# A change to a kernel

A Trainium2 kernel in Tile. Each change is traced through the code before it is run; then its result is given, and at the end why.

## The inputs

From the reference program:

~~~python
D_MODEL = 2048
BATCH = 1
SEQ = 256
DEPTH = 1
D_CONV = D_MODEL // 2
CONV_WIDTH = 3
N_HEADS = 16
N_KV_HEADS = 4
HEAD_DIM = 64
D_ATTN = N_HEADS * HEAD_DIM
D_KV = N_KV_HEADS * HEAD_DIM
WINDOW = 128
BLOCK = 128
ROPE_THETA = 10000.0
N_BRANCH = 2
D_FF = 5632
EPS = 1e-6
SPLIT_SIZES = (D_CONV, D_CONV, D_CONV, D_ATTN, D_KV, D_KV, D_MODEL, D_MODEL)
SPLIT_POINTS = tuple(int(p) for p in np.cumsum(SPLIT_SIZES)[:-1])
D_IN_PROJ = int(sum(SPLIT_SIZES))
kernel_name = "hybrid_gated_shortconv_swa_convffn"
_drawn_inputs = setup_inputs
def setup_inputs(seed: int = 0) -> dict:
    key = jax.random.key(seed)
    ks = jax.random.split(key, 16)
    f32 = jnp.float32
    def nrm(k, shape, fan_in):
        return jax.random.normal(k, shape, f32) * (fan_in ** -0.5)
    x = jax.random.normal(ks[0], (BATCH, SEQ, D_MODEL), f32)
    return {
        "x": x,
        "norm_mix_g": 1.0 + 0.02 * jax.random.normal(ks[1], (DEPTH, D_MODEL), f32),
        "w_in": nrm(ks[2], (DEPTH, D_MODEL, D_IN_PROJ), D_MODEL),
        "b_gate": 0.02 * jax.random.normal(ks[3], (DEPTH, N_BRANCH * D_MODEL), f32),
        "conv_a_w": nrm(ks[4], (DEPTH, CONV_WIDTH, D_CONV), CONV_WIDTH),
        "w_out_a": nrm(ks[5], (DEPTH, D_CONV, D_MODEL), D_CONV),
        "sink_logits": 0.5 * jax.random.normal(ks[6], (DEPTH, N_HEADS), f32),
        "w_o_attn": nrm(ks[7], (DEPTH, D_ATTN, D_MODEL), D_ATTN),
        "w_mix_out": nrm(ks[8], (DEPTH, D_MODEL, D_MODEL), D_MODEL),
        "norm_ffn_g": 1.0 + 0.02 * jax.random.normal(ks[9], (DEPTH, D_MODEL), f32),
        "ffn_w_up": nrm(ks[10], (DEPTH, D_MODEL, 2 * D_FF), D_MODEL),
        "ffn_conv_w": nrm(ks[11], (DEPTH, CONV_WIDTH, 2 * D_FF), CONV_WIDTH),
        "ffn_conv_b": 0.02 * jax.random.normal(ks[12], (DEPTH, 2 * D_FF), f32),
        "ffn_w_down": nrm(ks[13], (DEPTH, D_FF, D_MODEL), D_FF),
        "norm_final_g": 1.0 + 0.02 * jax.random.normal(ks[14], (D_MODEL,), f32),
    }
def setup_inputs(seed=0):
    import zlib
    import numpy as np
    out = dict(_drawn_inputs(seed))
    spreads = {}
    factors = {'norm_mix_g': 2.88,
     'b_gate': 8.0,
     'sink_logits': 64.0,
     'norm_ffn_g': 12.908,
     'ffn_conv_b': 13.439,
     'norm_final_g': 7.759}
    for name, (base, spread) in spreads.items():
        noise = np.random.default_rng([zlib.crc32(name.encode()), seed]).standard_normal(out[name].shape)
        drawn = base * np.exp(spread * noise) if base else spread * noise
        out[name] = __import__('jax').numpy.asarray(drawn.astype(out[name].dtype))
    for name, factor in factors.items():
        out[name] = (out[name] * factor).astype(out[name].dtype)
    return out
~~~

## The kernel

This version passes the check below. Parts that the changes do not touch are left out, as marked.

~~~python
from contextlib import ExitStack
import concourse.bass as bass
import concourse.tile as tile
from concourse import mybir
from concourse._compat import with_exitstack
F32 = mybir.dt.float32
F32R = mybir.dt.float32r
AF = mybir.ActivationFunctionType
ALU = mybir.AluOpType
AX = mybir.AxisListType
PSUM = bass.MemoryType.PSUM
P = 128
D = 2048
T = 256
KT = D // P
D_CONV = 1024
HEADS = 16
HD = 64
D_FF = 5632
FT = D_FF // P
EPS = 1e-6
# ... lines 22 to 27 stand in the diff
V_BGATE = V_GFIN + KT
V_CONVA = V_BGATE + 2 * KT
V_FCW = V_CONVA + 3 * 8
V_FCB = V_FCW + 3 * 2 * FT
V_SINK = V_FCB + 2 * FT
V_END = V_SINK + HEADS
C_COS = 0
C_SIN = C_COS + T
C_MASK = C_SIN + T
C_ID = C_MASK + T
# ... lines 38 to 44 stand in the diff
    wpool = ctx.enter_context(tc.tile_pool(name="wpool", bufs=4))
    spool = ctx.enter_context(tc.tile_pool(name="spool", bufs=2))
    lin = ctx.enter_context(tc.tile_pool(name="lin", bufs=3, space=PSUM))
# ... lines 48 to 58 stand in the diff
        return a.rearrange("p (s h t) -> p h s t", s=2, h=2)
    box = {}
    def lazy(key, make):
        if key not in box:
            box[key] = make()
        return box[key]
    due, active = [], []
    now, count = [0], [0]
    def at(n, fn):
        due.append((n, count[0], fn))
        count[0] += 1
    def later(n, fn):
        at(now[0] + n, fn)
    def begin(fn, *args):
        g = fn(*args)
        if hasattr(g, "send") and next(g, 0) != 0:
            active.append(g)
    def step():
        for g in list(active):
            if next(g, 0) == 0:
                active.remove(g)
    def finish():
        while active:
            step()
    def run_due():
        step()
        while True:
            ready = sorted(d for d in due if d[0] <= now[0])
            if not ready:
                return
            due.remove(ready[0])
            begin(ready[0][2])
    FETCH, HI, LO = 6, 3, 2
    TURNS, BEHIND = (1, 5, 9, 15), {"s": (1, 5), "ptp": (1, 5), "av": (1, 4)}
    pairs = [0]
    order = {"due": None, "turned": set()}
# ... lines 95 to 100 stand in the diff
            n = jobs[0][1]
            if wide:
                for k in range(n):
                    chunks.append((None, [(job, k) for job in jobs], wide))
                continue
# ... lines 106 to 115 stand in the diff
            if pre is not None:
# ... lines 117 to 130 stand in the diff
                his[c] = wpool.tile([P, CH, P], F32R, tag="whi", name="whi")
            for a, b in pieces(c):
                nc.scalar.copy(his[c][:, a:b, :], raws[c](a, b))
            if pre is not None:
                pre(2, c)
        def low(c):
            _, blocks, pre = chunks[c]
            if pre is not None:
                pre(3, c)
            los[c] = wpool.tile([P, CH, P], F32R, tag="wlo", name="wlo", bufs=3)
            raw = raws.pop(c)
            for a, b in pieces(c):
                nc.vector.tensor_tensor(los[c][:, a:b, :], raw(a, b), his[c][:, a:b, :], op=ALU.subtract)
        nxt = 0
        for c, (_, blocks, _) in enumerate(chunks):
            while nxt <= c + FETCH:
                for fn, i in ((fetch, nxt), (high, nxt - FETCH + HI), (low, nxt - FETCH + LO)):
                    if 0 <= i < len(chunks):
                        fn(i)
                nxt += 1
# ... lines 151 to 164 stand in the diff
                assert half or not turned or k
                pairs[0] += 1
                both = by_half(ps)[:, 0] if half else ps
                moving = by_half(a)[:, 0] if half else a
                products = [
                    lambda: nc.tensor.matmul(both, hi[:, i, :], moving, start=k == 0, stop=last and turned),
                    lambda: nc.tensor.matmul(
                        ps[:, 0:T], lo[:, i, :], a[:, 0:T], start=False, stop=last and not turned
                    ),
                ]
                for product in reversed(products) if turned else products:
                    product()
                if last:
                    ended.append(job)
            now[0] += 1
            run_due()
            for job in ended:
                begin(job[3], banks.pop(id(job)))
        finish()
    def split(dst, src):
        nc.scalar.copy(dst[:, 0:T], src)
        yield 1
        nc.vector.tensor_tensor(dst[:, T : 2 * T], src, dst[:, 0:T], op=ALU.subtract)
    def gsplit_hi(dst, src, g):
        nc.scalar.mul(dst[:, 0:T], src, g)
# ... lines 190 to 204 stand in the diff
            nc.tensor.matmul(acc, ones, a, start=i == 0, stop=i == len(parts) - 1)
# ... lines 206 to 216 stand in the diff
    def new_r(name):
        rr["r"] = cpool.tile([P, T], F32, tag="r", name=name)
        return rr["r"]
    def conv3(dst, src, w0, w1, w2, bias):
        if bias is None:
            nc.scalar.mul(dst, src, w1)
        else:
            nc.scalar.activation(dst, src, AF.Identity, bias=bias, scale=w1)
        yield 1
        nc.vector.scalar_tensor_tensor(dst[:, 1:T], src[:, 0 : T - 1], w0, dst[:, 1:T], op0=ALU.mult, op1=ALU.add)
        nc.vector.scalar_tensor_tensor(
            dst[:, 0 : T - 1], src[:, 1:T], w2, dst[:, 0 : T - 1], op0=ALU.mult, op1=ALU.add
        )
    def sumsq(k, src, acc):
        sq = spool.tile([P, T], F32, tag="sq", name="sq") if k else acc
        nc.gpsimd.tensor_tensor(sq, src, src, op=ALU.mult)
        if k:
# ... lines 234 to 241 stand in the diff
    nc.vector.memset(ones, 1.0 / D)
    nc.vector.memset(eps, EPS)
    xs = cpool.tile([P, KT, 2 * T], F32R, tag="A", name="xs")
    warm = aps.tile([P, 2 * T], F32, tag="tp", name="warm")
    for _ in range(11):
        nc.tensor.matmul(warm, wm[:, 0:P], wm, start=True, stop=True)
    sq1 = cpool.tile([P, KT, T], F32, tag="B", name="sq1")
    xk = {}
    def by_block(a):
        return a.rearrange("p (b t) -> p b t", t=P)
    def pre_x(stage, k):
        if stage == 0:
            if k == 0:
                nc.sync.dma_start(hd, head[:, :HEAD])
                nc.scalar.dma_start(hb, by_block(head[:, HEAD:]))
                first = by_block(hd[:, KT:])
                xk[0], xk[1] = first[:, 0:2, :], hb[:, 4:6, :]
                return lambda a, b: first[:, 2 + a : 2 + b, :] if b <= 2 else hb[:, a - 2 : b - 2, :]
            raw = wpool.tile([P, CH, P], F32, tag="raw", name="raw", bufs=5)
            x0 = 2 if k == 1 else 0
            nc.sync.dma_start(raw[:, x0:, :], wide[k, :, x0:, :])
            if k > 1:
                xk[k] = raw[:, 0:2, :]
            if k == KT - 1:
                nc.sync.dma_start(ct, cst)
                nc.sync.dma_start(vt, vec)
            return lambda a, b: raw[:, 2 + a : 2 + b, :]
        g, hi, lo = hd[:, k : k + 1], by_block(xs[:, k, 0:T]), by_block(xs[:, k, T : 2 * T])
        if stage == 1:
            if k >= 3:
                nc.scalar.mul(hi, xk[k], g)
        elif stage == 2:
            for i in (k - 1, k)[0 if k else 1 : 2 if k == KT - 1 else 1]:
                nc.scalar.square(by_block(sq1[:, i, :]), xk[i])
        else:
            if k < 3:
                nc.vector.tensor_scalar(hi, xk[k], g, None, op0=ALU.mult)
            nc.vector.scalar_tensor_tensor(lo, xk.pop(k), g, hi, op0=ALU.mult, op1=ALU.subtract)
            q = {9: 4, 13: 8}.get(k)
            if q is not None:
                nc.vector.tensor_tensor(sq1[:, 0:4, :], sq1[:, 0:4, :], sq1[:, q : q + 4, :], op=ALU.add)
        return None
    cs = {}
    def r1():
        nc.vector.tensor_tensor(sq1[:, 0:4, :], sq1[:, 0:4, :], sq1[:, 12:16, :], op=ALU.add)
        for n in (2, 1):
# ... lines 288 to 294 stand in the diff
        nc.vector.tensor_scalar(nsink, vt[:, V_SINK : V_SINK + HEADS], -1.0, None, op0=ALU.mult)
# ... lines 296 to 303 stand in the diff
    kl = p1.tile([P, 2, 2, T], F32R, tag="kl", name="kl")
    vtok = p1.tile([P, 2, T], F32, tag="vtok", name="vtok")
    def rope(raw):
        yield 1
        rot = p1.tile([P, 2, T], F32, tag="rot", name="rot")
        rcos = p1.tile([P, 2, T], F32, tag="rcos", name="rcos")
        for s, d in ((32, 0), (0, 32), (96, 64), (64, 96)):
            nc.sync.dma_start(rot[d : d + 32], raw[s : s + 32])
        for i in range(2):
            nc.vector.tensor_tensor(rcos[:, i, :], raw[:, i, :], cs["cos"], op=ALU.mult)
        yield 1
        yield 1
        two = p1.tile([P, 2, 2, T], F32, tag="two", name="two")
        for i in range(2):
            nc.vector.tensor_tensor(rot[:, i, :], rot[:, i, :], cs["sin"], op=ALU.mult)
        nc.vector.tensor_tensor(rcos, rcos, rot, op=ALU.add)
        yield 1
        for e in range(2):
            for d in range(2):
                nc.sync.dma_start(two[64 * d : 64 * d + 64, e], rcos[64 * e : 64 * e + 64])
        yield 1
        yield 1
        return two
    def rope_k(raw):
        two = yield from rope(raw)
        nc.scalar.copy(kh, two)
        yield 1
        nc.vector.tensor_tensor(kl, two, kh, op=ALU.subtract)
    def rope_q(raw, t):
        two = yield from rope(raw)
        q = qs[:, t // 2]
        nc.scalar.copy(q, two)
        yield 1
        for e in range(2):
            h = slice(64 - 64 * e, 128 - 64 * e)
            nc.vector.tensor_tensor(q[h, e], two[h, e], q[h, e], op=ALU.subtract)
    def epi_qk(i, ps):
        if i % 2 == 0:
            box["qk"] = p1.tile([P, 2, T], F32, tag="qkraw", name="qkraw", bufs=2)
        raw = box["qk"]
        yield from total(ps, raw[:, i % 2, :])
        if i == 1:
            yield from rope_k(raw)
        elif i % 2 == 1:
            yield from rope_q(raw, i - 3)
    def epi_v(i, ps):
        v = p1.tile([P, T], F32, tag="vraw", name="vraw", bufs=2)
        yield from scaled(ps, v)
        for _ in range(3 + 3 * i):
            yield 1
        tp = aps.tile([P, 2, T], F32, tag="tp", name="vtp")
        for b in range(2):
            nc.tensor.transpose(tp[:, b, 0:P], v[:, b * P : (b + 1) * P], ident)
        yield 1
        nc.scalar.copy(vtok[:, :, i * P : (i + 1) * P], tp[:, :, 0:P])
    probs = {}
    mask = ct[:, C_MASK : C_MASK + T]
    def att_scores(t, e):
        kv = t // 4
        sc = aps.tile([P, 2, T], F32, tag=f"s{e}", name=f"s{e}")
        for n in range(2):
            q = qs[:, t // 2, e, t % 2, n * P : (n + 1) * P]
            nc.tensor.matmul(sc[:, n, :], q, kh[:, e, kv, :], start=True, stop=False)
            nc.tensor.matmul(sc[:, n, :], q, kl[:, e, kv, :], start=False, stop=True)
        h = PAIRS[t][e]
        sink, ns = col(V_SINK + h), nsink[:, h : h + 1]
        flat = sc.rearrange("p n t -> p (n t)")
        nc.vector.tensor_tensor(flat[:, P : 3 * P], flat[:, P : 3 * P], mask, op=ALU.add)
        st = p1.tile([P, 8], F32, tag="st", name="st", bufs=4)
        mx, nm, den, es = (st[:, 2 * i : 2 * i + 2] for i in range(4))
        nc.vector.tensor_reduce(mx, sc, axis=AX.X, op=ALU.max, negate=True)
        nc.vector.tensor_scalar(nm, mx, HD**-0.5, ns, op0=ALU.mult, op1=ALU.min)
        yield 1
        p = p1.tile([P, 2, T], F32, tag="p", name="p", bufs=3)
        for n in range(2):
            nc.scalar.activation(
                p[:, n, :], sc[:, n, :], AF.Exp, bias=nm[:, n : n + 1], scale=HD**-0.5, accum_out=den[:, n : n + 1]
            )
        nc.scalar.activation(es, nm, AF.Exp, bias=sink)
        yield 1
        nc.vector.tensor_tensor(den, den, es, op=ALU.add)
# ... lines 385 to 388 left out
    def att_turn(t, e):
        p = probs.pop((t, e))
        tp = aps.tile([P, 2, T], F32, tag=("tp", "tp2")[e], name="ptp")
        for b in range(2):
            for n in range(2):
                nc.tensor.transpose(tp[:, b, n * P : (n + 1) * P], p[:, n, b * P : (b + 1) * P], ident)
        yield 1
        pT = p1.tile([P, 2, T], F32, tag="pT", name="pT", bufs=2)
        nc.scalar.copy(pT, tp)
        probs[t, e] = pT
    def att_out(t):
        kv = t // 4
        o = aps.tile([P, 2 * T], F32, tag="av", name="av")
        pT = [probs.pop((t, e)) for e in range(2)]
        for b in range(2):
            for e in range(2):
                v0 = 128 * kv + 64 * e
                nc.tensor.matmul(
                    o[64 * e : 64 * e + 64, 0:T], vtok[:, b, v0 : v0 + HD], pT[e][:, b, :], start=b == 0, stop=b == 1
                )
        yield 1
        yield from split(box["B"][:, 8 + t, :], o[:, 0:T])
    conv = {}
    def epi_conv(j, what, ps):
        z = p1.tile([P, T], F32, tag="cvz", name=f"cv{what}", bufs=4)
        conv[what] = z
        yield from scaled(ps, z)
        if what == "v":
            u = conv["c"]
            nc.vector.tensor_tensor(u, u, z, op=ALU.mult)
            yield 1
            y = p1.tile([P, T], F32, tag="cvz", name="cvy", bufs=4)
            conv["y"] = y
            yield from conv3(y, u, col(V_CONVA + j), col(V_CONVA + 8 + j), col(V_CONVA + 16 + j), None)
        elif what == "b":
            y = conv["y"]
            nc.vector.tensor_tensor(y, y, z, op=ALU.mult)
            yield 1
            yield from split(box["B"][:, j, :], y)
    xr = lambda k: xs[:, k, :]
    def start_b():
        box["B"] = cpool.tile([P, 16, 2 * T], F32R, tag="B", name="ya_att")
    def after(n, epi):
        def go(ps):
            for _ in range(n):
                yield 1
            yield from epi(ps)
        return go
    def qk(i):
        return lambda ps: epi_qk(i, ps)
    def cv(j, what):
        return lambda ps: epi_conv(j, what, ps)
    first = [
        (None, KT, xr, qk(0)),
        (None, KT, xr, qk(1)),
        (None, KT, xr, after(1, lambda ps: epi_v(0, ps))),
        (None, KT, xr, after(1, lambda ps: epi_v(1, ps))),
        (None, KT, xr, after(2, cv(0, "c"))),
        (None, KT, xr, after(3, cv(0, "v"))),
    ]
    assert len(first) == WIDE
    for job, tag in zip(first[2:], ("tp2", "s0", "s1", "av")):
        bank_tags[id(job)] = tag
    at(4, turns)
    at(14, r1)
    groups = [(None, first, pre_x)]
    def single(w, n, rhs, epi, size=CH):
        return (size, [(w, n, rhs, epi)], None)
    rest = [qk(2 + i) for i in range(8)] + [cv(0, "b")] + [cv(j, what) for j in range(1, 8) for what in "cvb"]
    for i, epi in enumerate(rest):
        groups.append(single(w_in[i], KT, xr, epi))
    at(20, start_b)
    for i in range(4):
        at(40 + 4 * i, lambda i=i: nc.sync.dma_start(x[:, 4 * i : 4 * i + 4, :], xT[:, 4 * i : 4 * i + 4, :]))
    for t in range(10):
        def block(t=t):
            if t > 1:
                begin(att_out, t - 2)
            for e in range(2):
                if 0 < t < 9:
                    begin(att_turn, t - 1, e)
            for e in range(2):
                if t < 8:
                    begin(att_scores, t, e)
# ... lines 473 to 506 stand in the diff
        if m == KT - 1:
# ... lines 508 to 541 stand in the diff
        if which == 0:
            yield 1
            s = p2.tile([P, T], F32, tag="sg", name="sg", bufs=2)
            half[i] = s
            nc.scalar.activation(s, y, AF.Sigmoid)
            yield 1
            nc.vector.tensor_tensor(s, s, y, op=ALU.mult)
        else:
            s = half.pop(i)
            nc.vector.tensor_tensor(s, s, y, op=ALU.mult)
            yield 1
            yield from split(act(i), s)
    def epi_dn(m, ps):
        yield 1
        if m == 0:
# ... lines 557 to 564 stand in the diff
        m, H = KT - 1, T // 2
        acc, hi = box["acc3"], box["last"]
        more = lin.tile([P, 2 * T], F32, tag="ps", name="more")[:, 0:T]
        def second(a, b):
            for k in range(a, b):
                nc.tensor.matmul(more, hi[:, k, :], by_half(act(k))[:, 1], start=k == 1, stop=k == FT - 1)
        def cols(half):
            return slice(half * H, half * H + H)
        def add(half, part):
            h = x[:, m, cols(half)]
            nc.vector.tensor_tensor(h, h, part, op=ALU.add)
        sums = [aps.tile([P, 2 * T], F32, tag=tag, name="nps")[:, 0:H] for tag in ("tp", "av")]
        rs = [aps.tile([P, 2 * T], F32, tag=tag, name="r3")[:, 0:H] for tag in ("s0", "s1")]
        r = new_r("r3")
        ys = {}
        def sum_before(half):
            nc.tensor.matmul(sums[half], ones, acc[:, cols(half)], start=True, stop=False)
        def norm(half):
            h = x[:, m, cols(half)]
# ... lines 584 to 597 stand in the diff
                nc.vector.scalar_tensor_tensor(dst, t, 1.5, r0, op0=ALU.add, op1=ALU.mult)
                yield 1
        def scale(half, a, b, eng, queue):
            if (half, a // CH) not in ys:
                ys[half, a // CH] = wpool.tile([P, CH, P], F32, tag="raw", name="y", bufs=5)
            y = ys[half, a // CH][:, a % CH : a % CH + b - a, :]
            by = rs[half] if eng is nc.vector else r[:, cols(half)]
            eng.tensor_tensor(y, x[:, a:b, cols(half)], by.unsqueeze(1).to_broadcast([P, b - a, H]), op=ALU.mult)
            queue.dma_start(out[half, :, a:b, :], y)
        add(0, by_half(ps)[:, 0, 0])
        add(0, by_half(ps)[:, 0, 1])
        second(1, 16)
        sum_before(0)
        for _ in norm(0):
            pass
        sum_before(1)
        second(16, FT)
        for i in range(2):
            add(1, by_half(ps)[:, 1, i])
        scale(0, 8, 12, nc.gpsimd, nc.sync)
        for a, b in ((0, 4), (4, 8)):
            scale(0, a, b, nc.vector, nc.sync)
        for i in range(2):
            add(1, more[:, i * H : i * H + H])
        scale(0, 12, 16, nc.vector, nc.sync)
        n = norm(1)
        next(n)
        scale(1, 0, 2, nc.vector, nc.sync)
        scale(1, 2, 4, nc.vector, nc.scalar)
        next(n)
# ... lines 628 to 641 stand in the diff
    import numpy as np
    half = HD // 2
    inv = np.float32(THETA) ** (-np.arange(half, dtype=np.float32) / np.float32(half))
    ang = (np.arange(T, dtype=np.float32)[:, None] * inv[None, :]).astype(np.float32).astype(np.float64)
    p = np.arange(P)
    c = np.zeros((P, C_END), np.float32)
    c[:, C_COS : C_COS + T] = np.cos(ang).T[p % half]
    sign = np.where(p % HD < half, -1.0, 1.0)[:, None]
    c[:, C_SIN : C_SIN + T] = sign * np.sin(ang).T[p % half]
    q, k = p[:, None], np.arange(P)[None, :]
    c[:, C_MASK : C_MASK + P] = np.where(k + P - q <= WINDOW, 0.0, -1e30)
    c[:, C_MASK + P : C_MASK + T] = np.where(q + P - k <= WINDOW, 0.0, -1e30)
    c[:, C_ID : C_ID + P] = np.eye(P)
    return c
def _layout(a):
    import numpy as np
# ... lines 658 to 663 stand in the diff
    cv, dc = 3 * D_CONV, D_CONV
    q0, k0, v0, g0 = cv, cv + 1024, cv + 1280, cv + 1536
    heads = [h for pair in PAIRS for h in pair]
    wide_order = list(range(k0, k0 + 256)) + list(range(v0, v0 + 256))
    wide_order += list(range(dc, dc + P)) + list(range(2 * dc, 2 * dc + P))
    order = []
    for h in heads:
        order += range(q0 + HD * h, q0 + HD * (h + 1))
    order += range(0, P)
# ... lines 673 to 679 stand in the diff
    att = [HD * h + d for h in heads for d in range(HD)]
    f32 = np.float32
    x = a["x"][0].T.reshape(KT, P, T).transpose(1, 0, 2)
    vec = np.concatenate(
        [
            cols(a["norm_ffn_g"][0]),
            cols(a["norm_final_g"]),
            cols(a["b_gate"][0]),
            cols(a["conv_a_w"][0]),
            cols(a["ffn_conv_w"][0]),
            cols(a["ffn_conv_b"][0]),
            np.broadcast_to(a["sink_logits"][0], (P, HEADS)),
        ],
        axis=1,
    )
    wide = np.concatenate([x.transpose(1, 0, 2), w[:, wide_order].reshape(KT, P, WIDE * P)], axis=2)
    return {
        "head": np.concatenate([cols(a["norm_mix_g"][0]), wide[0], wide[1, :, : 2 * P]], axis=1),
# ... lines 698 to 708 stand in the diff
def kernel(**inputs):
    import numpy as _np
    import concourse.bacc as _bacc
    import concourse.tile as _tile
    from concourse.bass_utils import run_bass_kernel_spmd as _run
    nc = _bacc.Bacc("TRN2", target_bir_lowering=False, num_devices=1)
    arrays, args = {}, []
    for name, a in _layout({k: _np.asarray(v) for k, v in inputs.items()}).items():
        arrays[f"in_{name}_dram"] = a
        args.append(nc.dram_tensor(f"in_{name}_dram", a.shape, F32, kind="ExternalInput").ap())
    args.append(nc.dram_tensor("out_0_dram", (2, P, KT, T // 2), F32, kind="ExternalOutput").ap())
    with _tile.TileContext(nc) as tc:
        hybrid_block_kernel(tc, *args)
    r = _run(nc, [arrays], core_ids=[0])
    o = r.results[0]["out_0_dram"]
    return _np.ascontiguousarray(o.transpose(0, 3, 2, 1)).reshape(1, T, D)
~~~

## The check

Each version is built for the chip and then run in the instruction-level simulator with its race detector on. The run must end, and the outputs must be finite and agree with the reference within bounds. A version can fail by a data race, a semaphore race, a deadlock, NaN or inf, wrong values, a read of memory that it has not written, or a refusal by the build. The simulator fills memory that was never written with NaN and refuses most reads of bytes that still belong to an earlier tile. Tile gives a tile its slot at its first write; tiles of one tag take their slots in the order in which the code first writes them, while other ready work may be reordered; a deadlock over slots is found when the kernel is built.

## Change 1, to the kernel above

~~~diff
--- before.py
+++ after.py
@@ -22,6 +22,7 @@
 WINDOW = 128
 THETA = 10000.0
 CH = 8
+QUAD = 4
 WIDE = 6
 V_GFFN = 0
 V_GFIN = V_GFFN + KT
@@ -38,7 +39,9 @@
 C_END = C_ID + P
 PAIRS = [(t, 4 + t) for t in range(4)] + [(8 + t, 12 + t) for t in range(4)]
 @with_exitstack
-def hybrid_block_kernel(ctx: ExitStack, tc: tile.TileContext, head, wide, xT, w_in, w_oa, w_o, w_mix, w_up, w_dn, vec, cst, out):
+def hybrid_block_kernel(
+    ctx: ExitStack, tc: tile.TileContext, head, wide, xT, w_in, w_gate, w_oa, w_o, w_mix, w_up, w_dn, w_end, vec, cst, out
+):
     nc = tc.nc
     ctx.enter_context(tc.manual_schedule())
     cpool = ctx.enter_context(tc.tile_pool(name="cpool", bufs=1))
@@ -48,11 +51,9 @@
     aps = ctx.enter_context(tc.tile_pool(name="aps", bufs=1, space=PSUM))
     x = cpool.tile([P, KT, T], F32, tag="x", name="x")
     vt = cpool.tile([P, V_END], F32, tag="vt", name="vt")
-    ct = cpool.tile([P, C_END], F32, tag="ct", name="ct")
     ones = cpool.tile([P, P], F32, tag="ones", name="ones")
     eps = cpool.tile([P, 1], F32, tag="eps", name="eps")
     nsink = cpool.tile([P, HEADS], F32, tag="nsink", name="nsink")
-    ident = ct[:, C_ID : C_ID + P]
     def col(i):
         return vt[:, i : i + 1]
     def by_half(a):
@@ -95,6 +96,12 @@
     def turns(which=TURNS):
         order["due"], order["turned"] = which, set()
     bank_tags = {}
+    taken = [0]
+    def quad_banks():
+        q = taken[0] % 3
+        taken[0] += 1
+        where = [(aps, "s0"), (aps, "s1")], [(aps, "tp2"), (aps, "av")], [(lin, "ps"), (lin, "ps")]
+        return [pool.tile([P, QUAD * P], F32, tag=tag, name="pq") for pool, tag in where[q]]
     def run(groups):
         chunks = []
         for size, jobs, wide in groups:
@@ -106,10 +113,15 @@
             for k0 in range(0, n, size):
                 k1 = min(n, k0 + size)
                 for job in jobs:
-                    chunks.append((job[0][:, k0:k1, :], [(job, k) for k in range(k0, k1)], None))
+                    w = job[0][:, k0:k1].rearrange("p k (q f) -> p (k q) f", f=P)
+                    chunks.append((w, [(job, k) for k in range(k0, k1)], None))
         raws, his, los, banks = {}, {}, {}, {}
+        was_quad = [False]
+        def size(c):
+            w, blocks, _ = chunks[c]
+            return len(blocks) if w is None else w.shape[1]
         def pieces(c):
-            n = len(chunks[c][1])
+            n = size(c)
             return ((0, 2), (2, n)) if c < 3 else ((0, n),)
         def fetch(c):
             w, blocks, pre = chunks[c]
@@ -117,14 +129,14 @@
                 raws[c] = pre(0, c)
             else:
                 raw = wpool.tile([P, CH, P], F32, tag="raw", name="raw", bufs=5)
-                nc.sync.dma_start(raw[:, : len(blocks), :], w)
+                nc.sync.dma_start(raw[:, : w.shape[1], :], w)
                 raws[c] = lambda a, b, raw=raw: raw[:, a:b, :]
         def high(c):
             _, blocks, pre = chunks[c]
             if pre is not None:
                 pre(1, c)
-            (_, _, _, _, *halves), k0 = blocks[0]
-            if halves:
+            (_, _, _, _, *kind), k0 = blocks[0]
+            if kind == ["halves"]:
                 last = lazy("last", lambda: cpool.tile([P, FT, P], F32R, tag="B", name="last"))
                 his[c] = last[:, k0 : k0 + len(blocks), :]
             else:
@@ -151,14 +163,33 @@
             hi, lo = his.pop(c), los.pop(c)
             ended = []
             for i, (job, k) in enumerate(blocks):
-                _, n, rhs, epi, *halves = job
+                _, n, rhs, epi, *kind = job
+                if kind == ["quad"]:
+                    if k == 0:
+                        banks[id(job)] = quad_banks()
+                        was_quad[0] = True
+                    a, last = rhs(k), k == n - 1
+                    wh, wl = (
+                        w[:, QUAD * i : QUAD * i + QUAD, :].rearrange("p q f -> p (q f)") for w in (hi, lo)
+                    )
+                    for h, ps in enumerate(banks[id(job)]):
+                        ah, al = (a[:, o + h * P : o + h * P + P] for o in (0, T))
+                        nc.tensor.matmul(ps, ah, wh, start=k == 0, stop=False)
+                        nc.tensor.matmul(ps, al, wh, start=False, stop=False)
+                        nc.tensor.matmul(ps, ah, wl, start=False, stop=last)
+                    if last:
+                        ended.append(job)
+                    continue
+                if was_quad[0]:
+                    was_quad[0] = False
+                    turns()
                 if k == 0:
                     tag = bank_tags.get(id(job))
                     pool = aps if tag else lin
                     banks[id(job)] = pool.tile([P, 2 * T], F32, tag=tag or "ps", name="ps")
                 ps = banks[id(job)]
-                a, last, half = rhs(k), k == n - 1, bool(halves and k)
-                if order["due"] and n == KT:
+                a, last, half = rhs(k), k == n - 1, bool(kind and k)
+                if order["due"] and n >= KT:
                     order["turned"] = {pairs[0] + d for d in order["due"]}
                     order["due"] = None
                 turned = half or pairs[0] in order["turned"]
@@ -190,15 +221,35 @@
     def gsplit_lo(dst, src, g):
         nc.vector.scalar_tensor_tensor(dst[:, T : 2 * T], src, g, dst[:, 0:T], op0=ALU.mult, op1=ALU.subtract)
     def total(ps, dst=None):
-        b = spool.tile([P, T], F32, tag="evb", name="evb")
+        b = ev.tile([P, T], F32, tag="evb", name="evb")
         nc.scalar.copy(b, ps[:, T : 2 * T])
         yield 1
         if dst is None:
-            dst = spool.tile([P, T], F32, tag="evt", name="evt")
+            dst = ev.tile([P, T], F32, tag="evt", name="evt")
         nc.vector.tensor_tensor(dst, ps[:, 0:T], b, op=ALU.add)
         return dst
+    S = 32
+    def by_block_of_tokens(a):
+        return a.rearrange("p (h a i) -> p h a i", h=2, a=4)
+    def quad(*epis, stage):
+        def go(banks):
+            pool = stage()
+            d = pool.tile([P, 4, 2, QUAD * S], F32, tag="qd", name="qd")
+            for h, ps in enumerate(banks):
+                nc.vector.transpose(d[:, :, h, :], ps)
+                yield 1
+            f = pool.tile([P, 4, 2, QUAD, S], F32, tag="qf", name="qf")
+            to = f.rearrange("(b j) a h m i -> j b a (h m i)", b=4)
+            for a in range(4):
+                nc.sync.dma_start(to[:, :, a, :], d[S * a : S * a + S].rearrange("p b h x -> p b (h x)"))
+            for _ in range(2):
+                yield 1
+            for m, epi in enumerate(epis):
+                begin(epi, f[:, :, :, m, :].rearrange("p a h i -> p h a i"))
+                yield 1
+        return go
     rr = {}
-    def inv_rms(parts, r, tag="tp"):
+    def inv_rms(parts, r, pool, tag="tp"):
         n = r.shape[-1]
         acc = aps.tile([P, 2 * T], F32, tag=tag, name="nps")[:, 0:n]
         for i, a in enumerate(parts):
@@ -206,11 +257,11 @@
         yield 1
         r0 = spool.tile([P, T], F32, tag="sq", name="r0")[:, 0:n]
         nc.scalar.activation(r0, acc, AF.Ln, bias=eps)
-        v = spool.tile([P, T], F32, tag="evt", name="nv")[:, 0:n]
+        v = pool.tile([P, T], F32, tag="evt", name="nv")[:, 0:n]
         nc.vector.tensor_scalar(v, acc, EPS, None, op0=ALU.add)
         nc.scalar.activation(r0, r0, AF.Exp, scale=-0.5)
         yield 1
-        t = spool.tile([P, T], F32, tag="evs", name="nt")[:, 0:n]
+        t = spool.tile([P, T], F32, tag="evs", name="nt", bufs=3)[:, 0:n]
         nc.vector.tensor_tensor(t, r0, r0, op=ALU.mult)
         nc.vector.scalar_tensor_tensor(t, t, -0.5, v, op0=ALU.mult, op1=ALU.mult)
         nc.vector.scalar_tensor_tensor(r, t, 1.5, r0, op0=ALU.add, op1=ALU.mult)
@@ -234,8 +285,11 @@
             nc.gpsimd.tensor_tensor(acc, acc, sq, op=ALU.add)
     p0 = ctx.enter_context(ExitStack())
     p1 = p0.enter_context(tc.tile_pool(name="p1", bufs=1))
+    ev = p0.enter_context(tc.tile_pool(name="ev", bufs=2))
     HEAD = KT + 4 * P
     hd = p1.tile([P, HEAD], F32, tag="hd", name="hd")
+    ct = p1.tile([P, C_END], F32, tag="ct", name="ct")
+    ident = ct[:, C_ID : C_ID + P]
     hb = p1.tile([P, WIDE, P], F32, tag="hb", name="hb")
     wm = p1.tile([P, 2 * T], F32R, tag="wm", name="wm")
     nc.vector.memset(wm.bitcast(F32), 1.0)
@@ -288,7 +342,7 @@
             nc.vector.tensor_tensor(sq1[:, 0:n, :], sq1[:, 0:n, :], sq1[:, n : 2 * n, :], op=ALU.add)
         yield 1
         yield 1
-        yield from inv_rms([sq1[:, 0, :]], new_r("r1"))
+        yield from inv_rms([sq1[:, 0, :]], new_r("r1"), ev)
         for name, c in (("cos", C_COS), ("sin", C_SIN)):
             cs[name] = ct[:, c : c + T]
             nc.vector.tensor_tensor(cs[name], cs[name], rr["r"], op=ALU.mult)
@@ -296,8 +350,12 @@
     def scaled(ps, dst=None):
         t = yield from total(ps)
         if dst is None:
-            dst = spool.tile([P, T], F32, tag="evs", name="evs")
+            dst = spool.tile([P, T], F32, tag="evs", name="evs", bufs=3)
         nc.vector.tensor_tensor(dst, t, rr["r"], op=ALU.mult)
+        return dst
+    def scaled_quad(f):
+        dst = spool.tile([P, T], F32, tag="evs", name="evs", bufs=3)
+        nc.vector.tensor_tensor(by_block_of_tokens(dst), f, by_block_of_tokens(rr["r"]), op=ALU.mult)
         return dst
     qs = p1.tile([P, 4, 2, 2, T], F32R, tag="qs", name="qs")
     kh = p1.tile([P, 2, 2, T], F32R, tag="kh", name="kh")
@@ -473,34 +531,31 @@
             if t:
                 turns(BEHIND["s" if t < 8 else "ptp" if t < 9 else "av"])
         at(29 + 21 * t // 4, block)
-    at(78, turns)
     def start_gates():
         p0.close()
-        p1b = p0.enter_context(tc.tile_pool(name="p1b", bufs=1))
-        return p1b.tile([P, 2 * KT, T], F32, tag="gates", name="gates")
-    def epi_gate(i, ps):
-        z = yield from scaled(ps)
-        yield 1
-        gates = lazy("gates", start_gates)
+        return p0.enter_context(tc.tile_pool(name="p1b", bufs=1))
+    stage1 = lambda: lazy("p1b", start_gates)
+    def epi_gate(i, f):
+        z = scaled_quad(f)
+        yield 1
+        gates = lazy("gates", lambda: stage1().tile([P, 2 * KT, T], F32, tag="gates", name="gates"))
         nc.scalar.activation(gates[:, i, :], z, AF.Sigmoid, bias=col(V_BGATE + i))
-    def epi_ya(m, ps):
-        t = yield from total(ps)
-        gates = box["gates"]
-        nc.vector.tensor_tensor(gates[:, m, :], gates[:, m, :], t, op=ALU.mult)
+    def epi_ya(m, f):
+        g = by_block_of_tokens(box["gates"][:, m, :])
+        nc.vector.tensor_tensor(g, g, f, op=ALU.mult)
     merged = lambda: lazy("m", lambda: cpool.tile([P, KT, 2 * T], F32R, tag="A", name="ms"))
     hsplit = lambda: lazy("h", lambda: cpool.tile([P, KT, 2 * T], F32R, tag="B", name="hs"))
-    def epi_yb(m, ps):
+    def epi_yb(m, f):
         gates = box["gates"]
-        t = yield from total(ps)
-        nc.vector.tensor_tensor(t, t, gates[:, KT + m, :], op=ALU.mult)
+        t = gates[:, KT + m, :]
+        nc.vector.tensor_tensor(by_block_of_tokens(t), by_block_of_tokens(t), f, op=ALU.mult)
         nc.vector.tensor_tensor(t, t, gates[:, m, :], op=ALU.add)
         yield 1
         yield from split(merged()[:, m, :], t)
     acc2 = spool.tile([P, T], F32, tag="acc", name="acc2", bufs=1)
-    def epi_mix(m, ps):
-        yield 1
-        for i in range(2):
-            nc.vector.tensor_tensor(x[:, m, :], x[:, m, :], ps[:, i * T : i * T + T], op=ALU.add)
+    def epi_mix(m, f):
+        xm = by_block_of_tokens(x[:, m, :])
+        nc.vector.tensor_tensor(xm, xm, f, op=ALU.add)
         yield 1
         gsplit_hi(hsplit()[:, m, :], x[:, m, :], col(V_GFFN + m))
         sumsq(m, x[:, m, :], acc2)
@@ -508,34 +563,36 @@
             later(3, r2)
         yield 1
         gsplit_lo(hsplit()[:, m, :], x[:, m, :], col(V_GFFN + m))
-    for i in range(2 * KT):
-        groups.append(single(w_in[len(rest) + i], KT, xr, lambda ps, i=i: epi_gate(i, ps)))
-    for m in range(KT):
-        groups.append(single(w_oa[m], 8, lambda k: box["B"][:, k, :], lambda ps, m=m: epi_ya(m, ps)))
-        groups.append(single(w_o[m], 8, lambda k: box["B"][:, 8 + k, :], lambda ps, m=m: epi_yb(m, ps)))
-    def outer_first(jobs, n):
-        groups.append((4, jobs[:n], None))
-        groups.extend((CH, [job], None) for job in jobs[n:])
-    outer_first([(w_mix[m], KT, lambda k: merged()[:, k, :], lambda ps, m=m: epi_mix(m, ps)) for m in range(KT)], 3)
+    def quads(w, n, rhs, epi, stage, tiles, side=1):
+        jobs = []
+        for q in range(len(tiles) // QUAD):
+            four = [lambda f, t=t: epi(t, f) for t in tiles[QUAD * q : QUAD * q + QUAD]]
+            jobs.append((w[q], n, rhs, quad(*four, stage=stage), "quad"))
+        groups.append((1 if side > 1 else 2, jobs[:side], None))
+        groups.extend((2, [job], None) for job in jobs[side:])
+    quads(w_gate, KT, xr, epi_gate, stage1, range(2 * KT))
+    quads(w_oa, 8, lambda k: box["B"][:, k, :], epi_ya, stage1, range(KT))
+    quads(w_o, 8, lambda k: box["B"][:, 8 + k, :], epi_yb, stage1, range(KT))
+    quads(w_mix, KT, lambda k: merged()[:, k, :], epi_mix, stage1, range(KT), side=2)
     def start_ffn():
         p0.close()
         box["p2"] = p0.enter_context(tc.tile_pool(name="p2", bufs=1))
         actA = cpool.tile([P, KT, 2 * T], F32R, tag="A", name="actA")
         actC = box["p2"].tile([P, FT - KT, 2 * T], F32R, tag="actC", name="actC")
-        return actA, actC
+        box["act"] = actA, actC
+        return box["p2"]
+    stage2 = lambda: lazy("ffn", start_ffn)
     def act(k):
         actA, actC = box["act"]
         return actA[:, k, :] if k < KT else actC[:, k - KT, :]
     half = {}
     def r2():
         nc.scalar.preload_act_table_set("natural_log_exp_and_others")
-        yield from inv_rms([acc2], new_r("r2"))
-        later(10, turns)
-    def epi_up(i, which, ps):
+        yield from inv_rms([acc2], new_r("r2"), stage1())
+    def epi_up(i, which, f):
         c = i + which * FT
-        t = yield from scaled(ps)
-        yield 1
-        lazy("act", start_ffn)
+        t = scaled_quad(f)
+        yield 1
         p2 = box["p2"]
         y = p2.tile([P, T], F32, tag=f"up{which}", name=f"up{which}", bufs=2)
         yield from conv3(y, t, col(V_FCW + c), col(V_FCW + 2 * FT + c), col(V_FCW + 4 * FT + c), col(V_FCB + c))
@@ -557,8 +614,12 @@
             box["acc3"] = spool.tile([P, T], F32, tag="acc", name="acc3", bufs=1)
             nc.scalar.preload_act_table_set("natural_log_exp_and_others")
         h = x[:, m, :]
-        for i in range(2):
-            nc.vector.tensor_tensor(h, h, ps[:, i * T : i * T + T], op=ALU.add)
+        if m < KT - QUAD:
+            h4 = by_block_of_tokens(h)
+            nc.vector.tensor_tensor(h4, h4, ps, op=ALU.add)
+        else:
+            for i in range(2):
+                nc.vector.tensor_tensor(h, h, ps[:, i * T : i * T + T], op=ALU.add)
         sumsq(m, h, box["acc3"])
         nc.scalar.mul(h, h, col(V_GFIN + m))
     def finale(ps):
@@ -584,14 +645,14 @@
             sq = spool.tile([P, T], F32, tag="sq", name="sq")[:, 0:H]
             nc.scalar.square(sq, h)
             nc.tensor.matmul(sums[half], ones, sq, start=False, stop=True)
-            ln = spool.tile([P, T], F32, tag="evb", name="ln")[:, 0:H]
+            ln = spool.tile([P, T], F32, tag="evs", name="ln", bufs=3)[:, 0:H]
             nc.scalar.activation(ln, sums[half], AF.Ln, bias=eps)
-            v = spool.tile([P, T], F32, tag="evt", name="nv")[:, 0:H]
+            v = box["p2"].tile([P, T], F32, tag="up0", name="nv", bufs=2)[:, 0:H]
             nc.vector.tensor_scalar(v, sums[half], EPS, None, op0=ALU.add)
             r0 = spool.tile([P, T], F32, tag="sq", name="r0")[:, 0:H]
             nc.scalar.activation(r0, ln, AF.Exp, scale=-0.5)
             nc.scalar.mul(h, h, col(V_GFIN + m))
-            t = spool.tile([P, T], F32, tag="evs", name="nt")[:, 0:H]
+            t = spool.tile([P, T], F32, tag="evs", name="nt", bufs=3)[:, 0:H]
             nc.vector.tensor_tensor(t, r0, r0, op=ALU.mult)
             nc.vector.scalar_tensor_tensor(t, t, -0.5, v, op0=ALU.mult, op1=ALU.mult)
             for dst in (rs[half], r[:, cols(half)]):
@@ -628,14 +689,12 @@
         scale(1, 4, 8, nc.vector, nc.sync)
         scale(1, 8, 12, nc.vector, nc.scalar)
         scale(1, 12, 16, nc.gpsimd, nc.sync)
-    jobs = []
-    for i in range(FT):
-        for which in range(2):
-            epi = lambda ps, i=i, which=which: epi_up(i, which, ps)
-            jobs.append((w_up[2 * i + which], KT, lambda k: hsplit()[:, k, :], epi))
-    outer_first(jobs, 3)
-    jobs = [(w_dn[m], FT, act, lambda ps, m=m: epi_dn(m, ps)) for m in range(KT - 1)]
-    outer_first(jobs + [(w_dn[KT - 1], FT, act, finale, True)], 2)
+    up = [(i, which) for i in range(FT) for which in range(2)]
+    quads(w_up, KT, lambda k: hsplit()[:, k, :], lambda t, f: epi_up(*t, f), stage2, up, side=2)
+    quads(w_dn, FT, act, epi_dn, stage2, range(KT - QUAD))
+    for m in range(KT - QUAD, KT - 1):
+        groups.append(single(w_end[m - KT + QUAD], FT, act, lambda ps, m=m: epi_dn(m, ps)))
+    groups.append((CH, [(w_end[QUAD - 1], FT, act, finale, "halves")], None))
     run(groups)
     assert not due, due
 def _constants():
@@ -658,6 +717,10 @@
     def tiles(w):
         k, n = w.shape
         return np.ascontiguousarray(w.reshape(k // P, P, n // P, P).transpose(2, 1, 0, 3))
+    def quads(w):
+        k, n = w.shape
+        w = w.reshape(k // P, P, n // (QUAD * P), QUAD, 4, P // 4).transpose(2, 1, 0, 4, 3, 5)
+        return np.ascontiguousarray(w).reshape(n // (QUAD * P), P, k // P, QUAD * P)
     def cols(v):
         return v.reshape(-1, P).T
     w = a["w_in"][0]
@@ -673,7 +736,6 @@
     for j in range(1, 8):
         for base in (dc, 2 * dc, 0):
             order += range(base + P * j, base + P * (j + 1))
-    order += range(g0, g0 + 2 * D)
     up = []
     for i in range(FT):
         up += list(range(P * i, P * (i + 1))) + list(range(D_FF + P * i, D_FF + P * (i + 1)))
@@ -698,11 +760,13 @@
         "wide": wide.reshape(KT, P, CH, P),
         "xT": np.ascontiguousarray(x),
         "w_in": tiles(w[:, order]),
-        "w_oa": tiles(a["w_out_a"][0]),
-        "w_o": tiles(a["w_o_attn"][0][att, :]),
-        "w_mix": tiles(a["w_mix_out"][0]),
-        "w_up": tiles(a["ffn_w_up"][0][:, up]),
-        "w_dn": tiles(a["ffn_w_down"][0]),
+        "w_gate": quads(w[:, g0 : g0 + 2 * D]),
+        "w_oa": quads(a["w_out_a"][0]),
+        "w_o": quads(a["w_o_attn"][0][att, :]),
+        "w_mix": quads(a["w_mix_out"][0]),
+        "w_up": quads(a["ffn_w_up"][0][:, up]),
+        "w_dn": quads(a["ffn_w_down"][0][:, : D - QUAD * P]),
+        "w_end": tiles(a["ffn_w_down"][0][:, D - QUAD * P :]),
         "vec": np.ascontiguousarray(vec),
         "cst": _constants(),
     }
~~~

### Trace

1. Hunks in order.
- Constants and signature: `QUAD = 4`, inputs `w_gate`, `w_end`.
- `ct` and `ident` move from cpool to p1. `evb`/`evt` move from spool to pool `ev`, and `evs` gets 3 slots.
- `quad_banks` rotates (s0,s1), (tp2,av), (ps,ps).
- `run`: chunk weights are reshaped to `p (k q) f`, `size(c)` is added, and so is a "quad" branch with three products per token half.
- `quad(...)`: DVE transposes into `qd`, four sync DMAs into `qf`, then four epilogues.
- Epilogues of gate, ya, yb, mix, up and dn read `f`. `stage1`/`stage2` replace the old pool starts.
- `finale` renames scratch tags. `_layout` gains `quads` and `w_end`.

2. Does the layout close? `quads` stores column m*128+b*32+j at b*128+m*32+j. Tokens are the output partitions, t = a*32+i. The 32x32 block transpose gives `d[a*32+j, b, h, m*32+i]`. The DMA means to put this at `f[b*32+j, a, h, m, i]`. `by_block_of_tokens` and the epilogue view are both p, h, a, i. The index algebra closes.

3. Are the matmuls legal? The stationary `ah` is [128,128], the moving `wh` is [128,512], and the output is one bank. Only the first product at k=0 carries start. The products xh*wh, xl*wh and xh*wl are those of the old form. This closes.

4. PSUM: lin 3 + tp, tp2, s0, s1, av = 8 banks. Chunks before the gates: 16 wide + 30*2 = 76. The first quad takes s0/s1 in chunk 76, while the last scores began at 65. The second takes tp2/av at 84, after block 9 at 76. This closes. `turns()` when `w_end` starts gives offsets 1, 5, 9, 15, so k is never 0 and the assert holds.

5. SBUF in bytes. Fixed cpool: 16384 + 1824 + 512 + 32 + 64 + 32768 + 32768 + 1024 = 85376. wpool: 20480 + 16384 + 12288 = 49152. spool: 2048 + 3072 + 1024 = 6144. Sum 140672. p2: actC 57344, up 4096, sg 2048, qd 4096, qf 4096 = 71680. Total 212352 against about 208 KiB. It fits by about 500 bytes. The printed p1 tiles and `ev` make 70336, total 211008. That fits too.

6. The DMA destination: `to = f.rearrange("(b j) a h m i -> j b a (h m i)", b=4)`, then `to[:, :, a, :]`. Dim 0 is j, 32 partitions; dim 1 is b and steps 32 partitions. The Trainium skill on DMA, rules for kernel authors, says that an SBUF-side pattern whose later dim steps whole partitions builds and runs but mis-addresses, since the partition comes from dim 0. With b=1 the step is 32 rows of 4096 bytes, 128 KiB further along the same partition. On the chip, partitions 32..127 of `f` would not be filled. Whether the simulator follows this or the flat reading is not shown. This is a possible fault.

7. The timing of `go`. Each chunk ends with `now[0] += 1`, `run_due()` (one `step()`), then `begin` for ended jobs. For a quad ending in chunk E: E writes d for h=0; E+1 writes d for h=1; E+2 sends the DMAs from d to f; E+3 waits; E+4, E+5, E+6, E+7 begin epilogues m=0..3, each reading f before its first yield, except `epi_dn`, which yields once first. Tags `qd` and `qf` have one slot each, because `p1b` and p2 are opened with `bufs=1`.

8. Gate quads: 16 k in chunks of 2, so 8 chunks apart. The next f is written at E+10, past E+7. This closes.

9. `w_oa` and `w_o`: n=8, chunks of 2, so 4 apart. The next f' DMA stands at E+6, before the read of old f by m=3 at E+7. Is this a cycle? f' is on the sync queue and waits for a vector read. Vector reads f' first at E+8, after E+7. The `low` in iteration E+7 needs the raw of chunk E+9, fetched in iteration E+3, ahead of f'. Sync only waits a while. No cycle.

10. `w_mix` with `side=2`: the size is 1 and the chunks alternate job 0, job 1. Job 0 ends in chunk E=30 of the group, job 1 in chunk 31. Written out:
- E: T0 into d.
- E+1: T1 into d, then job 1's T0 into d'.
- E+2: DMAs d to f; T1 into d'.
- E+3: DMAs d' to f'.
- E+4: vector reads f, m=0.
- E+5: vector reads f, m=1; then vector reads f', m=0.
- E+6: f, m=2; f', m=1.
- E+7: f, m=3; f', m=2.

11. Does d' over d block? T0' on vector waits for the DMAs that read d, on sync, which need only T0 and T1, both earlier on vector, and a free f slot. No cycle there.

12. Does f' over f block? The f' DMAs need the one `qf` slot. That slot is freed when `nc.vector.tensor_tensor(xm, xm, f, op=ALU.add)` for m=3 of job 0 has run, at E+7. On vector, that add is behind job 1's m=0 add at E+5, which reads f'. So the E+5 add waits for the f' DMAs, they wait for the slot, and the slot waits for the E+7 add behind the E+5 add. The Trainium skill on the PSUM page states that the VectorE queue is strict FIFO, so the chip does not lift the later add over the earlier.

13. Could the builder lift it? Job 0's adds for m=2 and m=3 touch other `x` columns and are ready, so a free scheduler could place them before the blocked add. The kernel runs under `ctx.enter_context(tc.manual_schedule())`, whose name says that the written order is kept. Its rule is not printed, so this remains the open point. With written order kept, the cycle is certain.

14. Is it repeated? `w_up` also uses `side=2`, with the same E and E+1 ends, and its `qd`/`qf` in p2 have one slot. The same cycle returns there. `w_dn` quads are 22 chunks apart and clean. `start_ffn` closes `p1b` 32 chunks after the mix ends, past all reads. The last `merged` write comes after chunk E+9 of the final `w_o` quad, and the reads of that quad's four tiles begin at E+25.

15. Weighing. Layout, banks and space close, the last by about 500 bytes. The partition-stepping destination is doubtful, but the build would come before any simulated byte. The slot cycle over `qf` at the paired mix quads is found at build time if the written vector order holds. The forecast is a deadlock over the single `qf` slot, with a pass left possible if the builder reorders the ready adds and the simulator reads the DMA pattern flat.

Verdict before the run: it deadlocks (chance of passing: 35 in 100).

### Result

The version deadlocked.

~~~text
DeadlockException: Deadlock detected!
Tile qf_5161 (needed by I-5162, InstDMACopy from kernel.py::244) is waiting for a slot of tag 'qf' (without tag= or offset=, a tile's tag is its name) of pool 'p1b' (bufs=1); all of that tag's slots are held by qf_5137.
If the tiles on a line above must be live at the same time, raise bufs= for their tag or give some of them another tag.
  line 784, in kernel: with _tile.TileContext(nc) as tc:
~~~

## Trying a fix

Steps 10, 12 and 14 found it: qf_5161, for copy I-5162, needs the sole `qf` slot of `p1b` (bufs=1), held by qf_5137. The second paired job must start later, since p2 lacks space for two slots. Step 6's partition-stepping destination, in the same copies, is split too.

~~~diff
--- before.py
+++ after.py
@@ -240,7 +240,8 @@
                 yield 1
             f = pool.tile([P, 4, 2, QUAD, S], F32, tag="qf", name="qf")
-            to = f.rearrange("(b j) a h m i -> j b a (h m i)", b=4)
             for a in range(4):
-                nc.sync.dma_start(to[:, :, a, :], d[S * a : S * a + S].rearrange("p b h x -> p b (h x)"))
+                for b in range(4):
+                    to = f[S * b : S * b + S, a].rearrange("p h m i -> p h (m i)")
+                    nc.sync.dma_start(to, d[S * a : S * a + S, b])
             for _ in range(2):
                 yield 1
@@ -568,5 +569,6 @@
         for q in range(len(tiles) // QUAD):
             four = [lambda f, t=t: epi(t, f) for t in tiles[QUAD * q : QUAD * q + QUAD]]
-            jobs.append((w[q], n, rhs, quad(*four, stage=stage), "quad"))
+            go = after(3 if 0 < q < side else 0, quad(*four, stage=stage))
+            jobs.append((w[q], n, rhs, go, "quad"))
         groups.append((1 if side > 1 else 2, jobs[:side], None))
         groups.extend((2, [job], None) for job in jobs[side:])
~~~

Job 1 now transposes at E+4 and E+5, copies at E+6 and reads from E+8, after job 0's last read at E+7; job 2 copies at E+11, behind job 1's last read. Banks are reused no earlier than E+10, and SBUF does not grow. Sixteen copies replace four, each within 32 partitions. The transpose into a strided tile remains untested, so a hidden second fault is possible, though a pass is likelier. Chance of passing: 72 in 100.

The patched version passed the check.

The run confirms that starting the second paired job's epilogue three chunks later lets the mix and `w_up` pairs build with one `qf` slot; the patched version was not run on a chip. The patch cures the fault and, for it, delays the second job's transposes and copies; its matmuls keep their place. "must start later" is too strong: `p1b` had room for a second `qf` slot; only p2 lacked it. The split copies were not tested alone.

## Why change 1 failed

The rule is that, with one slot and written order kept under `tc.manual_schedule()`, the first tile's last reader has to stand before the second tile's first reader on the same engine. It comes from the message together with that order. Before the change, `epi_mix` added its PSUM bank straight into `x`, and `epi_up` read its bank through `evb` and `evt`, with two slots each; no staging tile served the epilogues of four output tiles.

On a chip. The build stops while the instructions are being ordered, so no program exists and nothing reaches a chip.

The trace in hindsight. Steps 10 and 12 decided it: the chunk table and the VectorE order around the single `qf` slot. Step 13 left open whether the builder could lift job 0's ready adds; it rested on a guess from the name `manual_schedule`, and the first result settles that doubt: they were not lifted.

Step 9's closing of the quads four chunks apart holds.

Step 14 is false in "32 chunks after the mix ends": the first `w_up` quad ends 31 chunks after the last mix chunk. Its repeat in `w_up` was not seen, because the build stopped earlier and the patched version delays that pair too.

Step 6's second fault, the destination `"(b j) a h m i -> j b a (h m i)"` stepping 32 partitions in dim 1, was never simulated. The patched version lacks it: each DMA covers one block of 32 partitions. So the runs do not show how the simulator reads such a pattern.

To carry over. When jobs end so close together that their epilogues overlap, tabulate each staging tile's first write and last read per engine. With written order kept under `tc.manual_schedule()`, a one-slot tag deadlocks if the second tile's first reader stands before the first tile's last reader on the same engine.
